# A change to a kernel

A Trainium2 kernel in raw Bass. Each change is traced through the code before it is run; then its result is given, and at the end why.

## The inputs

From the reference program:

~~~python
D_MODEL = 1024
BATCH = 1
SEQ = 1024
DEPTH = 2
CTX_LEN = 256
GRID_W = 64
MIX_W = D_MODEL
FOURIER_W = MIX_W // 4
FOURIER_GROUPS = 4
FOURIER_GD = FOURIER_W // FOURIER_GROUPS
POOL_W = MIX_W // 4
POOL_WINDOWS = (2, 4, 8, 16)
POOL_GD = POOL_W // len(POOL_WINDOWS)
ATTN_W = MIX_W - FOURIER_W - POOL_W
QK_DIM = 64
V_DIM = 2 * QK_DIM
N_HEADS = ATTN_W // V_DIM
QK_W = N_HEADS * 2 * QK_DIM
Q_BLOCK = 128
ROPE_THETA = 10000.0
EPS = 1e-6
A_OFF = 0
B_OFF = A_OFF + FOURIER_W
Q_OFF = B_OFF + POOL_W
K_OFF = Q_OFF + QK_W
V_OFF = K_OFF + QK_W
G_OFF = V_OFF + ATTN_W
IN_W = G_OFF + MIX_W
DEPTH_2 = 1
CHUNK = 64
SUB = 16
N_SUB = CHUNK // SUB
A_HEADS = 8
A_DK = 128
A_KEY = A_HEADS * A_DK
A_DV = D_MODEL // A_HEADS
B_HEADS = 4
B_KEY = D_MODEL // 2
B_DK = B_KEY // B_HEADS
B_DV = D_MODEL // B_HEADS
B_RANK = 16
B_GATE_NORM = 16.0
C_HEADS = 8
C_DK = 128
C_KEY = C_HEADS * C_DK
C_DV = D_MODEL // C_HEADS
C_CONV = 4
C_QKV = 2 * C_KEY + D_MODEL
D_FF = 4 * D_MODEL
def setup_inputs(seed=0):
    out = dict(first_inputs(seed))
    for name, value in second_inputs(seed + 1).items():
        if name != "x":
            out[name + "_2"] = value
    return out
def setup_inputs(seed=0):
    import zlib
    import numpy as np
    out = dict(_drawn_inputs(seed))
    spreads = {}
    factors = {'qk_norm_g': 8.0, 'lam_vecs': 2.81, 'subln_g': 3.789}
    for name, (base, spread) in spreads.items():
        noise = np.random.default_rng([zlib.crc32(name.encode()), seed]).standard_normal(out[name].shape)
        drawn = base * np.exp(spread * noise) if base else spread * noise
        out[name] = jnp.asarray(drawn.astype(out[name].dtype))
    for name, factor in factors.items():
        out[name] = (out[name] * factor).astype(out[name].dtype)
    return out
~~~

## The kernel

This version passes the check below. Parts that the changes do not touch are left out, as marked.

~~~python
from contextlib import ExitStack, contextmanager
import math
import concourse.bass as bass
import concourse.mybir as mybir
F32 = mybir.dt.float32
F32R = mybir.dt.float32r
ALU = mybir.AluOpType
ACT = mybir.ActivationFunctionType
AX = mybir.AxisListType
P = 128
D = 1024
KD = D // P
SEQ, CTX = 1024, 256
NT, NTC = SEQ // P, CTX // P
NTA = NT + NTC
DEPTH = 2
EPS = 1e-6
CH = 512
FW = 256
HEADS, QK, DV = 4, 64, 128
# ... lines 21 to 24 left out
FF = 4096
CK = 128
NCK = SEQ // CK
LEVELS = 7
# ... lines 29 to 41 left out
    before = nc.snapshot_sems()
# ... lines 43 to 45 left out
def modulations(C):
    nc, ins = C.nc, C.ins
# ... lines 48 to 50 left out
    with ExitStack() as st:
        sb = lambda n, s: st.enter_context(nc.sbuf_tensor(f"m_{n}", s, F32))
        sem = lambda n: nc.alloc_semaphore(f"m_{n}")
# ... lines 54 to 63 left out
        ps = st.enter_context(nc.psum_tensor("m_ps", [P, NB, CH], F32))
# ... lines 65 to 133 left out
        def _(act):
# ... lines 135 to 139 left out
            act.copy(C.narrow_hi[:], narrow[:]).then_inc(s_hi, 1)
        @block.tensor
        def _(pe):
            def turn(l):
                pe.wait_ge(s_ev, NCH * l + 4)
                if l == 0:
                    pe.wait_ge(s_id, 16)
                for j in range(16):
                    mm = pe.transpose(psT[:, l, j, :], mrow[:, l, j * P:(j + 1) * P], C.ident[0:2, 0:2])
                mm.then_inc(s_T, 1)
# ... lines 150 to 198 left out
def norm_transpose(C, tag, segs, first_loads):
    nc = C.nc
    with ExitStack() as st:
        sb = lambda n, s: st.enter_context(nc.sbuf_tensor(f"{tag}_{n}", s, F32))
        sem = lambda n: nc.alloc_semaphore(f"{tag}_{n}")
# ... lines 204 to 208 left out
        pt = st.enter_context(nc.psum_tensor(f"{tag}_pt", [P, 2, KD, P], F32))
# ... lines 210 to 227 left out
        def _(act):
            act.sem_inc(s_eA, 2)
            for (t0, m, r), n0 in zip(segs, bases):
                with act.Fori(0, m // 2) as i:
# ... lines 232 to 236 left out
                    for b in range(2):
# ... lines 238 to 243 left out
                        act.copy(part(C.hi, 0, t0 + 2 * i + b), full[:, b, 0:KD // 2]).then_inc(s_eA, 1)
# ... lines 245 to 292 left out
def norm_project(C, tag, x_in, norms, segs, gains=()):
    nc, ins = C.nc, C.ins
    NB = 8
    SG = 4
    KH = KD // 2
    with ExitStack() as st:
        sb = lambda n, s, dt=F32: st.enter_context(nc.sbuf_tensor(f"{tag}_{n}", s, dt))
        sem = lambda n: nc.alloc_semaphore(f"{tag}_{n}")
# ... lines 301 to 311 left out
        ps = st.enter_context(nc.psum_tensor(f"{tag}_ps", [P, NB, CH], F32))
# ... lines 313 to 320 left out
        s_st = [sem(f"stored{q}") for q in range(SG)]
# ... lines 322 to 340 left out
            per = len(s["tiles"]) if s["kind"] == "token" else 2 * (CH // P)
# ... lines 342 to 351 left out
        def _(pe):
# ... lines 353 to 358 left out
                            t = s["tiles"][j]
# ... lines 360 to 365 left out
            def turn(i):
                pe.wait_ge(s_xs, i + 1)
                if i > 0:
                    pe.wait_ge(s_pA, i)
                    pe.wait_ge(s_pD, i)
                for k in range(KD):
                    mm = pe.transpose(pt[:, k, :], xs[:, i % 2, k * P:(k + 1) * P], C.ident[:])
                mm.then_inc(s_T, 1)
# ... lines 374 to 436 left out
        def wait_taken(eng, s, i, u):
            gp = s["group"] * s["per"]
            eng.wait_ge(s_mm, s["n0"] + gp * i + u + 1)
            eng.wait_ge(s_st[u % SG], 16 * (s["n0"] // SG + (gp // SG) * i + u // SG + 1))
        @block.scalar
        def _(act):
            act.sem_inc(s_eA, NB // 2)
            def split(kh, c):
                act.wait_ge(s_raw[kh], 16 * (c + 1))
                act.copy(wh[:, kh], raw[:, kh]).then_inc(s_wh[kh], 1)
            def take(s, i, u):
                wait_taken(act, s, i, u)
                act.activation(stg[:, u % SG, :], ps[:, u, :], s["act"] or ACT.Copy, scale=0.5 if s["act"] == ACT.Tanh else 1.0).then_inc(s_eA if u % 2 == 0 else s_eD, 1)
# ... lines 450 to 456 left out
            def shape(i):
# ... lines 458 to 466 left out
                act.copy(part(C.hi, 0, t), full[:, i % 2, 0:KH]).then_inc(s_hA, 1)
# ... lines 468 to 478 left out
        def _(pool):
# ... lines 480 to 493 left out
            if gains:
                pool.wait_ge(s_on, 16 * len(gains))
# ... lines 496 to 545 left out
        def _(sp):
            for q in range(SG):
                sp.sem_inc(s_st[q], 16)
# ... lines 549 to 567 left out
            def step(s, i, b, target, chunk):
# ... lines 569 to 572 left out
                for j in range(s["per"]):
# ... lines 574 to 580 left out
                        t = s["tiles"][j]
# ... lines 582 to 585 left out
                    sp.dma_start(dst, stg[:, u % SG, :]).then_inc(s_st[u % SG], 16)
# ... lines 587 to 589 left out
            for q, s in enumerate(plan):
# ... lines 591 to 598 left out
            for q in range(SG):
                sp.wait_ge(s_st[q], 16 * (total // SG + 1))
def prepare(C, l):
    nc, ins = C.nc, C.ins
    last = l == DEPTH - 1
    tiles = NT if last else NTA
    NR = 3
    with ExitStack() as st:
# ... lines 607 to 613 stand in the diff
        wfb = sb("wfb", [P, 2, P])
# ... lines 615 to 621 stand in the diff
        rs = sb("rs", [P, 2, 16])
        nrm = sb("nrm", [P, 2, 2 * 512])
        t1 = sb("t1", [P, 2 * 512])
        gq = sb("gq", [P, 2, QK])
        cg = sb("cg", [P, 2, NT, QK])
        sg = sb("sg", [P, 2, NT, QK])
        ps = st.enter_context(nc.psum_tensor(f"f{l}_ps", [P, 8, CH], F32))
# ... lines 629 to 635 stand in the diff
        s_sq = sem("qk_squared")
        s_ms = sem("qk_sums")
        s_rs = sem("qk_rs")
# ... lines 639 to 642 left out
        s_ab = sem("ab_loaded")
        s_tab = sem("tables_loaded")
        s_z = sem("diagonals_zeroed")
        s_wd = sem("diagonals_loaded")
        s_wp = sem("w_pool_scaled")
        s_dft = [sem(f"dft_loaded{b}") for b in range(2)]
        s_dftc = sem("context_dft_loaded")
        s_g = sem("G_product")
        s_gc = sem("G_ready")
        s_y = sem("token_dft")
        s_yc = sem("token_dft_taken")
        s_p = sem("windows_done")
# ... lines 655 to 663 stand in the diff
        def _(sp):
            def load_qk(n):
                if n >= NR:
# ... lines 667 to 682 stand in the diff
                sp.dma_start(wfb[o:o + QK, g // 2, o:o + QK], ins["w_fourier"][l, g]).then_inc(s_wd, 16)
                sp.dma_start(wpb[o:o + QK, g // 2, o:o + QK], ins["w_pool"][l, g]).then_inc(s_wd, 16)
            sp.dma_start(gq[:].rearrange("p a b -> p (a b)"),
                         ins["qk_norm_g"][l].rearrange("a b -> (a b)").partition_broadcast(P)).then_inc(s_rope, 16)
            for q in range(2):
                for w in range(2):
                    sp.dma_start((cg, sg)[q][:, w], ins["t_rope"][q].rearrange("(t p) n -> p t n", p=P)).then_inc(s_rope, 16)
# ... lines 690 to 707 stand in the diff
                pe.wait_ge(s_n, n + 1)
                if n >= 2:
                    pe.wait_ge(s_tk, n - 1)
                for c in range(cols(n)[0] // P, 8):
# ... lines 712 to 724 stand in the diff
                pe.wait_ge(s_yc, UX + d - 1)
                for k in range(NTC):
                    mm = pe.matmul(py(d)[:, 0:CTX], ab[:, NT + k, c * P:(c + 1) * P], dftc[:, g, k, :], start=(k == 0), stop=(k == NTC - 1))
                mm.then_inc(s_y, 1)
            def windows(t):
# ... lines 730 to 735 stand in the diff
                    near += [(t - 1, 3)] * (t > a) + [(t + 1, 4)] * (t < z)
                    o = QK * (g % 2)
                    for q, (src, kind) in enumerate(near):
# ... lines 739 to 787 stand in the diff
                a, z = cols(n)
                act.wait_ge(s_raw[n % NR], 16 * (n // NR + 1))
                if n >= 2:
                    act.wait_ge(s_ms, n - 1)
                act.activation(sq[:, n % 2, a:z], raw[:, n % NR, a:z], ACT.Square).then_inc(s_sq, 1)
            def take_qk(n):
                act.wait_ge(s_T, n + 1)
                if cols(n)[0] == 0:
# ... lines 796 to 836 stand in the diff
            pool.memset(wpb[:], 0.0).then_inc(s_z, 1)
            def roots(n):
# ... lines 839 to 847 stand in the diff
                roots(n)
        @block.vector
        def _(dve):
# ... lines 851 to 899 left out
            for n in range(NTA):
                normed(n)
                if n + 2 < NTA:
                    sums(n + 2)
def attention_out(C, l, x_in, x_out):
    nc, ins = C.nc, C.ins
    SCALE = QK ** -0.5
    lam_init = 0.8 - 0.6 * math.exp(-0.3 * l)
    tiles = NT if l == DEPTH - 1 else NTA
    U = HEADS * tiles
    with ExitStack() as st:
        sb = lambda n, s: st.enter_context(nc.sbuf_tensor(f"a{l}_{n}", s, F32))
        sem = lambda n: nc.alloc_semaphore(f"a{l}_{n}")
        pr = sb("pr", [P, 2, 2, SEQ + CTX])
        df = sb("df", [P, SEQ + CTX])
        pT = sb("pT", [P, NTA, P])
# ... lines 916 to 918 left out
        sm = sb("sm", [P, 2, 2, 2])
        ri = sb("ri", [P, 2, 6])
        ms_ = sb("minus_scale", [P, 1])
# ... lines 922 to 927 stand in the diff
        sub = sb("sub", [P, DV])
        y = sb("y", [P, D])
        yT = sb("yT", [P, 2, KD, P])
# ... lines 931 to 933 left out
        ps = st.enter_context(nc.psum_tensor(f"a{l}_ps", [P, 8, CH], F32))
        scx = lambda m: ps[:, 2 * m:2 * m + 2, :].rearrange("p a b -> p (a b)")
        scc = lambda m: ps[:, 4, m * CTX:(m + 1) * CTX]
        tp = lambda r: ps[:, 5 + r, :]
        po = ps[:, 7, :]
        s_w = sem("w_loaded")
# ... lines 940 to 945 stand in the diff
        s_c = sem("first_map_context_done")
        s_s0 = sem("first_map_scores_done")
        s_s = sem("scores_done")
# ... lines 949 to 951 left out
        s_t = sem("turned")
        s_tc = sem("turned_taken")
        s_o = sem("pv_done")
        s_oc = sem("pv_taken")
# ... lines 956 to 958 left out
        s_y = sem("y_ready")
# ... lines 960 to 964 left out
        keys = lambda t: (0, NTA) if t < NT else (NT, NTC)
        batches = lambda t: [(i, min(4, keys(t)[1] - i)) for i in range(0, keys(t)[1], 4)]
        ring_T, ring_y, at = [0] * U, [0] * tiles, 0
        for n in range(HEADS * (tiles + 2)):
            t, h = unit(n)
            if h == 2 and 0 <= t - 1 < tiles:
                ring_y[t - 1] = at
                at += 2
            if n < U:
                ring_T[n] = at
                at += len(batches(t))
        def out_piece(t, h):
            return {3: (t - 1, 0, 0), 0: (t - 2, 0, 1), 1: (t - 2, 1, 0), 2: (t - 2, 1, 1)}[h]
        @block.sync
        def _(sp):
            def load(t):
# ... lines 981 to 986 stand in the diff
                sp.dma_start(xt[:, t % 2, :], x_in(t)).then_inc(s_x[t % 2], 16)
            def store_x(t):
                sp.wait_ge(s_xu, t + 1)
# ... lines 990 to 998 left out
            for t in range(tiles):
                if t + 2 < tiles:
                    load(t + 2)
                store_x(t)
                if t + 2 < tiles:
                    load_x(t + 2)
            for b in range(2):
                sp.wait_ge(s_xs[b], 16 * (tiles // 2))
        @block.tensor
        def _(pe):
            def scores(n):
# ... lines 1010 to 1012 left out
                lhs = lambda m: C.qT[m * QK:(m + 1) * QK, h, t * P:(t + 1) * P]
                rhs = lambda m, a, z: C.kT[m * QK:(m + 1) * QK, h, a:z]
                pe.matmul(scc(0), lhs(0), rhs(0, SEQ, SEQ + CTX), start=True, stop=True).then_inc(s_c, 1)
# ... lines 1016 to 1021 left out
                pe.matmul(scc(1), lhs(1), rhs(1, SEQ, SEQ + CTX), start=True, stop=True).then_inc(s_s, 1)
            def turn_y(t):
                pe.wait_ge(s_y, t + 1)
                for r in range(2):
                    if r == 0:
                        pe.wait_ge(s_tc, ring_y[t])
                    else:
                        pe.wait_ge(s_oc, min(U, HEADS * (t + 1) + 2))
# ... lines 1030 to 1032 left out
            def turn_probs(n, q):
# ... lines 1034 to 1037 left out
                turned = h == 2 and t >= 1
                if q == 0:
                    pe.wait_ge(s_d, n + 1)
                    if n > 0:
                        pe.wait_ge(s_tc, ring_T[n] - 1 if turned else ring_T[n])
                if q == 1 and n > 0:
                    pe.wait_ge(s_tc if turned else s_oc, ring_T[n] if turned else n)
# ... lines 1045 to 1049 left out
            def values(n):
# ... lines 1051 to 1053 left out
                if n > 0:
                    pe.wait_ge(s_oc, n)
# ... lines 1056 to 1058 left out
                mm.then_inc(s_o, 1)
# ... lines 1060 to 1088 left out
        def _(act):
# ... lines 1090 to 1101 left out
            def take_probs(n, q):
                first, count = batches(unit(n)[0])[q]
                act.wait_ge(s_t, ring_T[n] + q + 1)
                act.copy(pT[:, first:first + count, :].rearrange("p a b -> p (a b)"), tp(q % 2)[:, 0:count * P]).then_inc(s_tc, 1)
            def take_y(t):
                for r in range(2):
# ... lines 1108 to 1110 left out
                    act.copy(yT[:, t % 2, 4 * r:4 * r + 4, :].rearrange("p a b -> p (a b)"), tp(r)).then_inc(s_tc, 1)
            def silu(t):
                act.wait_ge(s_g[t % 2], 16 * (t // 2 + 1))
# ... lines 1114 to 1132 left out
        def _(dve):
# ... lines 1134 to 1153 left out
            def combine(n):
# ... lines 1155 to 1168 left out
                dve.scalar_tensor_tensor(df[:, 0:nk * P], pr[:, b, 1, z], ri[:, b, 2:3], pr[:, b, 0, z],
                                         ALU.mult, ALU.add).then_inc(s_d, 1)
            def take(n):
                t, h = unit(n)
                dve.wait_ge(s_o, n + 1)
                dve.tensor_scalar(oa[:, t % 2, h * DV:(h + 1) * DV], tp(1)[:, 0:P], ri[:, n % 2, 0:1], None, ALU.mult).then_inc(s_oc, 1)
# ... lines 1175 to 1178 left out
                dve.tensor_reduce(ms[:, t % 2, :], sq[:].rearrange("p (h n) -> p h n", h=HEADS), AX.X, ALU.add).then_inc(s_ms, 1)
            def gated(t):
                b = t % 2
# ... lines 1182 to 1188 stand in the diff
                dve.wait_ge(s_rs, t + 1)
                for h in range(HEADS):
                    c = slice(2 * FW + h * DV, 2 * FW + (h + 1) * DV)
                    e = dve.scalar_tensor_tensor(y[:, c], oa[:, b, h * DV:(h + 1) * DV], rs[:, b, h:h + 1], g[:, b, c],
                                                 ALU.mult, ALU.mult)
                e.then_inc(s_y, 1)
            def update(t, half):
# ... lines 1196 to 1199 left out
                dve.tensor_tensor(up[:], po, gate[:, 0 if t < NT else 1, c], ALU.mult).then_inc(s_up, 1)
# ... lines 1201 to 1208 left out
            for n in range(HEADS * (tiles + 2)):
# ... lines 1210 to 1229 left out
def small_projections(C):
    nc, ins = C.nc, C.ins
    BH = B_HEADS
    with ExitStack() as st:
        sb = lambda n, s: st.enter_context(nc.sbuf_tensor(f"s_{n}", s, F32))
        sem = lambda n: nc.alloc_semaphore(f"s_{n}")
        low = sb("low", [2 * RANK, SEQ])
        pl = st.enter_context(nc.psum_tensor("s_pl", [P, 2, CH], F32))
        pc = st.enter_context(nc.psum_tensor("s_pc", [P, NT, 2 * RANK], F32))
        pg = st.enter_context(nc.psum_tensor("s_pg", [P, 4, CH], F32))
# ... lines 1240 to 1242 left out
        s_g = sem("logits_done")
# ... lines 1244 to 1247 left out
        def _(pe):
# ... lines 1249 to 1254 left out
            for h in range(2):
                pe.wait_ge(s_lc, h + 1)
                for c in range(BH):
# ... lines 1258 to 1260 left out
                    pe.matmul(pg[:, c, :], C.wg[:, c * P:(c + 1) * P], low[0:RANK, h * CH:(h + 1) * CH],
                              start=True, stop=True).then_inc(s_g, 1)
# ... lines 1263 to 1268 left out
        def _(act):
            for h in range(2):
                for c in range(0, BH, 2):
                    act.wait_ge(s_g, BH * h + c + 1)
                    act.activation(C.gk[:, c, h * CH:(h + 1) * CH], pg[:, c, :], ACT.Identity, bias=C.bg[:, c:c + 1]).then_inc(s_gA, 1)
        @block.vector
        def _(dve):
# ... lines 1276 to 1278 left out
            for h in range(2):
                for c in range(1, BH, 2):
                    dve.wait_ge(s_g, BH * h + c + 1)
# ... lines 1282 to 1285 left out
def gated_linear(C):
    nc, ins = C.nc, C.ins
# ... lines 1288 to 1293 left out
    HALF = (LEVELS + 1) // 2
# ... lines 1295 to 1302 left out
    with ExitStack() as st:
        sb = lambda n, s: st.enter_context(nc.sbuf_tensor(f"g_{n}", s, F32))
        sem = lambda n: nc.alloc_semaphore(f"g_{n}")
# ... lines 1306 to 1318 left out
        S = sb("S", [P, 2, VB])
# ... lines 1320 to 1325 left out
        po = st.enter_context(nc.psum_tensor("g_po", [P, 2, CH], F32))
        pS = st.enter_context(nc.psum_tensor("g_pS", [P, CH], F32))
        s_tab = sem("tables_loaded")
        s_z = [sem(f"logits_loaded{b}") for b in range(2)]
# ... lines 1330 to 1342 left out
        s_o = sem("o_done")
        s_oc = sem("o_taken")
# ... lines 1345 to 1348 left out
        s_st = [sem(f"head_stored{b}") for b in range(2)]
        block = st.enter_context(nc.Block())
        at = lambda m: (m // NCK, m % NCK)
        upd = lambda m: UPD * (m // NCK) + m % NCK
        @block.sync
        def _(sp):
# ... lines 1355 to 1362 left out
            def load_z(n):
                sp.dma_start(z[:, n % 2, :], C.pt_dram[T_AF + n * P:T_AF + (n + 1) * P, :]).then_inc(s_z[n % 2], 16)
# ... lines 1365 to 1368 left out
            def store(n):
                dv = width(n)
                o_dram, j = (C.o_dram[0], n) if first(n) else (C.o_dram[1], n - A_HEADS)
                sp.wait_ge(s_on, n + 1)
                sp.dma_start(o_dram[:, j * dv:(j + 1) * dv].rearrange("(c p) n -> p c n", p=P),
                             o[:, n % 2, :, 0:dv]).then_inc(s_st[n % 2], 16)
            load_z(0)
            load(0)
            sp.dma_start(restart[:], ins["t_restart"]).then_inc(s_tab, 16)
            sp.dma_start(masks[:], ins["t_levels"]).then_inc(s_tab, 16)
# ... lines 1379 to 1382 left out
            for m in range(M):
# ... lines 1384 to 1390 left out
                if c == NCK - 1 and n + 2 < H:
                    sp.wait_ge(s_o, m + 1)
# ... lines 1393 to 1396 left out
            for b in range(2):
                sp.wait_ge(s_st[b], 16 * (H // 2))
        @block.scalar
        def _(act):
            def prepare(p, s):
                n, c0, c1 = parts[p]
                b, t, GS = n % 2, slice(c0 * CK, c1 * CK), 1.0 if first(n) else 1.0 / 16.0
                if s == 0:
                    if first(n):
                        act.wait_ge(s_z[b], 16 * (n // 2 + 1))
# ... lines 1407 to 1419 left out
                elif s == 2:
                    act.wait_ge(s_b, p + 1)
                    act.activation(el[:, b, c0:c1], bb[:, b].rearrange("p (c t) -> p c t", c=NCK)[:, c0:c1, CK - 1], ACT.Exp, scale=GS)
                    act.activation(X[:, b, LEVELS, t], bb[:, b, t], ACT.Exp, scale=GS).then_inc(s_exp, 1)
                else:
                    lev = LEVELS + 1 if s == 3 else s - 4
                    act.wait_ge(s_sub, (LEVELS + 1) * p + s - 2)
                    act.activation(X[:, b, lev, t], X[:, b, lev, t], ACT.Exp, scale=GS).then_inc(s_exp, 1)
            def take_k(m):
                act.wait_ge(s_kT, upd(m) + 1)
                act.copy(kd[:, m % 2], pk[:, 0:CK]).then_inc(s_kc, 1)
# ... lines 1431 to 1445 left out
            for m in range(M):
# ... lines 1447 to 1449 left out
                act.wait_ge(s_o, m + 1)
                if c == 0 and n >= 2:
                    act.wait_ge(s_st[n % 2], 16 * (n // 2))
                dv = width(n)
                act.activation(sq[:, m % 2, 0:dv], po[:, m % 2, 0:dv], ACT.Square, accum_out=ss[:, n % 2, c:c + 1])
                act.copy(o[:, n % 2, c, 0:dv], po[:, m % 2, 0:dv]).then_inc(s_oc, 1)
# ... lines 1456 to 1467 left out
        def _(dve):
            dve.wait_ge(s_tab, 32)
# ... lines 1470 to 1500 left out
            def mask(m):
                dve.wait_ge(s_A, m + 1)
                if m >= 2:
                    dve.wait_ge(s_o, m - 1)
                if first(at(m)[0]):
                    dve.tensor_tensor(am[:, m % 2], pa[:, m % 2], masks[:], ALU.mult).then_inc(s_am, 1)
                else:
                    dve.tensor_tensor(am[:, m % 2], pa[:, m % 2], masks[:], ALU.mult)
                    dve.drain()
                    dve.tensor_tensor(am[:, m % 2, 0:HALF], am[:, m % 2, 0:HALF], am[:, m % 2, HALF:2 * HALF], ALU.add).then_inc(s_am, 1)
# ... lines 1511 to 1538 left out
        def _(pool):
            def roots(n):
                pool.wait_ge(s_oc, NCK * (n + 1))
# ... lines 1542 to 1562 left out
        def _(pe):
# ... lines 1564 to 1578 left out
            for m in range(M):
# ... lines 1580 to 1590 left out
                if m >= 2:
                    pe.wait_ge(s_oc, m - 1)
# ... lines 1593 to 1600 left out
                mm.then_inc(s_o, 1)
def merge_out(C):
    nc, ins = C.nc, C.ins
    br = [N_AG, N_BG, N_CG]
    NJ = len(br)
    with ExitStack() as st:
        sb = lambda n, s: st.enter_context(nc.sbuf_tensor(f"y_{n}", s, F32))
        sem = lambda n: nc.alloc_semaphore(f"y_{n}")
# ... lines 1609 to 1618 left out
        pt = st.enter_context(nc.psum_tensor("y_pt", [P, 2, KD, P], F32))
        po = st.enter_context(nc.psum_tensor("y_po", [P, 2, 2, CH], F32))
# ... lines 1621 to 1623 left out
        s_y = sem("y_ready")
        s_T = sem("y_transposed")
        s_Tc = sem("yT_taken")
        s_o = sem("product_done")
# ... lines 1628 to 1632 left out
        def _(sp):
# ... lines 1634 to 1644 left out
            for t in range(NT):
                load_x(t)
                if t + 2 < NT:
                    sp.wait_ge(s_y, t + 1)
                    load(t + 2)
        @block.scalar
        def _(act):
            def take(t):
                if t >= 2:
                    act.wait_ge(s_o, 2 * (t - 1))
                act.wait_ge(s_T, t + 1)
                act.copy(yT[:, t % 2], pt[:, t % 2]).then_inc(s_Tc, 1)
            take(0)
            for t in range(NT):
                if t + 1 < NT:
                    take(t + 1)
                act.wait_ge(s_o, 2 * t + 2)
# ... lines 1662 to 1704 left out
        def _(pe):
            def turn(t):
                pe.wait_ge(s_y, t + 1)
                if t >= 2:
                    pe.wait_ge(s_Tc, t - 1)
                for k in range(KD):
                    mm = pe.transpose(pt[:, t % 2, k, :], y[:, t % 2, k * P:(k + 1) * P], C.ident[:])
                mm.then_inc(s_T, 1)
# ... lines 1713 to 1726 left out
def gated_delta(C):
    nc, ins = C.nc, C.ins
    H = C_HEADS
    NL = 2 * (LEVELS - 1)
    with ExitStack() as st:
        sb = lambda n, s: st.enter_context(nc.sbuf_tensor(f"d_{n}", s, F32))
        sem = lambda n: nc.alloc_semaphore(f"d_{n}")
# ... lines 1734 to 1736 left out
        turned = sb("turned", [P, LEVELS + 1, CK])
# ... lines 1738 to 1766 left out
        S = sb("S", [P, 2, CK])
# ... lines 1768 to 1772 left out
        ps = st.enter_context(nc.psum_tensor("d_ps", [P, 8, CH], F32))
# ... lines 1774 to 1780 left out
        s_st = [sem(f"head_stored{b}") for b in range(2)]
# ... lines 1782 to 1963 left out
        def _(dve):
# ... lines 1965 to 2056 left out
            for h in range(H):
# ... lines 2058 to 2064 left out
                for lev in range(1, LEVELS):
                    for hf in range(2):
                        dve.wait_ge(s["P"], NL * h + 2 * (lev - 1) + hf + 1)
                        dve.tensor_tensor(Pm[:, 4 * hf:4 * hf + 4], ps[:, 4 + hf].rearrange("p (c t) -> p c t", t=CK),
                                          turned[:, lev].unsqueeze(1).to_broadcast([P, 4, CK]), ALU.mult).then_inc(s["P_taken"], 1)
# ... lines 2070 to 2259 left out
def mlp(C, half, out):
    nc, ins = C.nc, C.ins
    FT = FF // P
    UC = FF // CH
# ... lines 2264 to 2266 left out
    with ExitStack() as st:
        sb = lambda n, s, dt=F32: st.enter_context(nc.sbuf_tensor(f"u{half}_{n}", s, dt))
        sem = lambda n: nc.alloc_semaphore(f"u{half}_{n}")
# ... lines 2270 to 2280 left out
        ps = st.enter_context(nc.psum_tensor(f"u{half}_ps", [P, 8, CH], F32))
        s_tab = sem("post_loaded")
# ... lines 2283 to 2288 left out
        s_r = sem("relu_ready")
# ... lines 2290 to 2299 left out
        def _(sp):
# ... lines 2301 to 2303 left out
            sp.dma_start(post[:], ins["ln_mlp_post_2"][0].partition_broadcast(P)).then_inc(s_tab, 16)
# ... lines 2305 to 2308 left out
            with sp.Fori(0, DL // 2) as i:
                for b in range(2):
                    sp.wait_ge(s_wl[b], UC + i)
# ... lines 2312 to 2324 left out
        def _(pe):
            pe.sem_inc(s_r, 8)
            with pe.Fori(0, UC // 2) as i:
                for a in range(2):
                    for kh in range(2):
                        pe.wait_ge(s_wl[kh], 2 * i + a + 1)
                        for c in range(4):
                            q = 4 * a + c
                            if kh == 0:
                                pe.wait_ge(s_r, 8 * i + q + 1)
# ... lines 2335 to 2343 left out
            pe.wait_ge(s_r, FT + 8)
            def down(i, first, last):
                for x in range(4):
                    b, k = x // 2, x % 2
                    if k == 0:
                        pe.wait_ge(s_wl[b], UC + i + 1)
# ... lines 2350 to 2390 left out
        def _(act):
            def weights(b, count):
                act.wait_ge(s_raw[b], 16 * count)
                act.copy(wh[:, b], raw[:, b]).then_inc(s_wh[b], 1)
            def take(n, q):
                act.wait_ge(s_up, n + 1)
                act.wait_ge(s_rf, n + 1)
                act.activation(r[:, q % 2], ps[:, q], ACT.Relu).then_inc(s_r, 1)
            def hidden(f, b):
                act.copy(uh[:, b], uT[:, ds(f, 1), :].rearrange("p a b -> p (a b)")).then_inc(s_uh, 1)
# ... lines 2401 to 2412 left out
        def _(dve):
# ... lines 2414 to 2417 left out
            def take(n, q):
                dve.wait_ge(s_r, n + 9)
# ... lines 2420 to 2426 left out
            dve.wait_ge(s_tab, 16)
# ... lines 2428 to 2434 left out
def second_block(C, out, x_in):
    nc, ins = C.nc, C.ins
    C.pt_dram = nc.dram_tensor("pt_dram", (T_C + 3 * D, SEQ), F32, kind="Internal").ap()
    C.pn_dram = nc.dram_tensor("pn_dram", (SEQ, N_M + 3 * D), F32, kind="Internal").ap()
    C.o_dram = [nc.dram_tensor(f"o{b}_dram", (SEQ, D), F32, kind="Internal").ap() for b in "abc"]
    with ExitStack() as s2:
        sb = lambda n, shape, dt=F32, k=s2: k.enter_context(nc.sbuf_tensor(n, shape, dt))
        spare = sb("spare", [P, KD * D])
        C.gk = spare[:, 0:B_HEADS * SEQ].rearrange("p (h t) -> p h t", h=B_HEADS)
        C.normed = spare[:, B_HEADS * SEQ:].rearrange("p (b c n) -> p b c n", b=2, c=NCK)
        C.relu = spare[:, KD * CH:KD * CH + 2 * CH].rearrange("p (b n) -> p b n", b=2)
        C.w_out = spare[:].rearrange("p (k n) -> p k n", k=KD)
        C.raw = spare[:, 0:KD * CH].rearrange("p (b n) -> p b n", b=2)
        C.ab = sb("ab2", [P, NT, 2 * C_HEADS])
        C.post = spare[:, KD * CH + 2 * CH:KD * CH + 2 * CH + D]
        with fresh_semaphores(nc):
            with ExitStack() as s3:
# ... lines 2452 to 2456 left out
                pt, pn = C.pt_dram, C.pn_dram
# ... lines 2458 to 2472 left out
        with fresh_semaphores(nc):
            C.s_raw = [[nc.alloc_semaphore(f"u{half}_raw{b}_loaded") for b in range(2)] for half in range(2)]
            C.s_out = nc.alloc_semaphore("rows_stored")
            C.scale = C.mlp_scale
# ... lines 2477 to 2482 left out
def tables():
    import numpy as np
    f = np.float32
    out = {"t_ident": np.eye(P, dtype=f)}
    for name, n in (("t_dft_x", SEQ), ("t_dft_c", CTX)):
        jk = np.outer(np.arange(n), np.arange(n)) % n
        ang = 2 * np.pi * jk / n
        out[name] = (np.stack([np.cos(ang), np.sin(ang)]) / np.sqrt(n)).astype(f)
    ang = 2 * np.pi * (np.outer(np.arange(QK), np.arange(QK)) % QK) / QK
    chan = np.zeros((2, P, P))
    for o in (0, QK):
# ... lines 2494 to 2499 stand in the diff
        full = np.zeros((L, L))
        for t in range(L):
            a, b = max(t - w // 2, 0), min(t + w - w // 2 - 1, L - 1)
            full[a:b + 1, t] = 1.0 / (b - a + 1)
        full -= np.eye(L)
        for kind, (r, c) in enumerate(((0, 0), (1, 1), (3, 3), (0, 1), (1, 0))):
            band[:, kind, g, :] = full[r * P:(r + 1) * P, c * P:(c + 1) * P]
    out["t_band"] = band.astype(f)
    t = np.arange(SEQ)
    half = QK // 2
    inv = (10000.0 ** (-np.arange(0, half, 2, dtype=f) / half)).astype(f)
    r, c = (t // 64).astype(f)[:, None] * inv, (t % 64).astype(f)[:, None] * inv
    ang = np.concatenate([r, r, c, c], axis=1).astype(np.float64)
    sign = np.tile(np.repeat([-1.0, 1.0], QK // 4), 2)
    out["t_rope"] = np.stack([np.cos(ang), np.sin(ang) * sign]).astype(f)
    i = np.arange(CK)
    lv = np.zeros((CK, LEVELS + 1, CK))
# ... lines 2517 to 2527 left out
def build(nc, ins, out):
    C = Shared()
    C.nc, C.ins = nc, ins
    C.x_dram = [nc.dram_tensor(f"x{l}_dram", (SEQ + CTX, D), F32, kind="Internal").ap() for l in range(DEPTH)]
# ... lines 2532 to 2536 left out
    C.p_dram = nc.dram_tensor("p_dram", (SEQ + CTX, INW), F32, kind="Internal").ap()
    with ExitStack() as st:
        sb = lambda n, s, k=st: k.enter_context(nc.sbuf_tensor(n, s, F32))
        C.ident = sb("ident", [P, P])
        C.minus_half = sb("minus_half", [P, 16])
        C.n_eps = sb("n_eps", [P, len(NORMED), 16])
        C.ones = sb("ones", [P, P])
        C.shifts = [sb(f"shift{l}", [P, 2, KD]) for l in range(DEPTH)]
        C.scales = [sb(f"scale{l}", [P, 2, KD]) for l in range(DEPTH)]
        C.neglams = [sb(f"neglam{l}", [P, 16])[:, 0:1] for l in range(DEPTH)]
        C.zero_shift = sb("zero_shift", [P, 2, KD])
        C.mix_scale = sb("mix_scale", [P, 2, KD])
        C.mlp_scale = sb("mlp_scale", [P, 2, KD])
        C.bg = sb("bg", [P, 16])
# ... lines 2551 to 2556 stand in the diff
        for l in range(DEPTH):
            last = l == DEPTH - 1
            C.shift, C.scale, C.neglam = C.shifts[l], C.scales[l], C.neglams[l]
            with fresh_semaphores(nc):
                with ExitStack() as s2:
                    C.hi = s2.enter_context(nc.sbuf_tensor(f"hi{l}", [P, KD, SEQ + CTX], F32R))
                    C.lo = s2.enter_context(nc.sbuf_tensor(f"lo{l}", [P, KD, SEQ + CTX], F32R))
                    w = ins["w_in"][l]
                    c = slice(K0, G0) if last else slice(0, INW)
                    norm_project(C, f"p{l}", x_of[l], [(0, NT, 0), (NT, NTC, 1)], [
# ... lines 2567 to 2573 stand in the diff
                    C.v_sb = sb(f"v{l}", [P, NTA, 512], s1)
                    attention_out(C, l, x_of[l], x_of[l + 1])
        second_block(C, out, x_of[DEPTH])
# ... lines 2577 to 2581 left out
def kernel(**inputs):
    import numpy as np
    import concourse.bacc as bacc
    from concourse.bass_utils import run_bass_kernel_spmd
    arrays = {n: np.ascontiguousarray(inputs[n]) for n in _INS}
    arrays.update(tables())
    nc = bacc.Bacc("TRN2", target_bir_lowering=False, num_devices=1)
    ins = {n: nc.dram_tensor(n, a.shape, F32, kind="ExternalInput").ap() for n, a in arrays.items()}
    out = nc.dram_tensor("out", (1, SEQ, D), F32, kind="ExternalOutput").ap()
# ... lines 2591 to 2593 left out
~~~

## The check

Each version is built for the chip and then run in the instruction-level simulator with its race detector on. The run must end, and the outputs must be finite and agree with the reference within bounds. A version can fail by a data race, a semaphore race, a deadlock, NaN or inf, wrong values, a read of memory that it has not written, or a refusal by the build. The simulator fills memory that was never written with NaN and refuses most reads of bytes that still belong to an earlier tile.

## Change 1, to the kernel above

~~~diff
--- before.py
+++ after.py
@@ -607,7 +607,13 @@
         sb = lambda n, s: st.enter_context(nc.sbuf_tensor(f"f{l}_{n}", s, F32))
         sem = lambda n: nc.alloc_semaphore(f"f{l}_{n}")
         ab = sb("ab", [P, tiles, 2 * FW])
+        mixf = sb("mixf", [P, tiles, 2 * FW])
         dft = sb("dft", [P, 2, NT, CH])
+        nyq = sb("nyq", [P, 1])
+        flip = sb("flip", [P, P])
+        G1n = sb("G1n", [P, 2, P])
+        ytx = sb("ytx", [P, 2, 2, CH + 1])
+        rev = sb("rev", [P, 2, FW])
         dftc = sb("dftc", [P, 2, NTC, CTX])
         chan = sb("chan", [P, 2, P])
         band = sb("band", [P, 5, 4, P])
@@ -615,7 +621,7 @@
         wpb = sb("wpb", [P, 2, P])
         psc = sb("psc", [P, 2, P])
         G = sb("G", [P, 2, 2, P])
-        yt = sb("yt", [P, 2, 2, tiles * P])
+        ytc = sb("ytc", [P, 2, 2, CTX])
         raw = sb("raw", [P, NR, 2 * 512])
         sq = sb("sq", [P, 2, 2 * 512])
         ss = sb("ss", [P, 2, 16])
@@ -629,7 +635,9 @@
         py = lambda d: ps[:, d % 2, :]
         pg = ps[:, 2, :].rearrange("p (g c n) -> p g c n", g=2, c=2)
         pp = lambda t: ps[:, 2 + t % 2, 0:2 * P].rearrange("p (c n) -> p c n", c=2)
-        po = lambda t: ps[:, 2 + t % 2, :]
+        po = lambda t: ps[:, 2 + at[t] % 2, :]
+        pn = lambda c: ps[:, 3, c:c + 1]
+        pr = lambda t: ps[:, t % 2, 0:FW]
         pt = lambda n: ps[:, 4 + 2 * (n % 2):6 + 2 * (n % 2), :].rearrange("p b (k n) -> p (b k) n", n=P)
         s_rope = sem("rope_loaded")
         s_raw = [sem(f"qk_loaded{b}") for b in range(NR)]
@@ -655,9 +663,15 @@
         s_pc = sem("windows_taken")
         s_o = sem("branch_out")
         s_oc = sem("branch_out_taken")
+        s_r = sem("turned_rows")
+        s_rc = sem("turned_rows_taken")
+        s_st = sem("rows_stored")
         block = st.enter_context(nc.Block())
-        order = [(h, g) for h in range(2) for g in range(2)]
-        UX, UC = 8, 0 if last else 4
+        UX, UC = 4, 0 if last else 4
+        HALF = NT // 2
+        outs = [0, 1, 4, 5, 2, 3, 6, 7] + list(range(NT, tiles))
+        at = {t: i for i, t in enumerate(outs)}
+        turned = [4, 5, 6, 7]
         def cols(n):
             return (512, 1024) if n >= NT and last else (0, 1024)
         @block.sync
@@ -667,16 +681,17 @@
                     sp.wait_ge(s_free, n - NR + 1)
                 a, z = cols(n)
                 sp.dma_start(raw[:, n % NR, a:z], C.p_dram[n * P:(n + 1) * P, Q0 + a:Q0 + z]).then_inc(s_raw[n % NR], 16)
-            def load_dft(q):
-                h, g = order[q]
-                if q >= 2:
-                    sp.wait_ge(s_y, 2 * (q - 1))
-                sp.dma_start(dft[:, q % 2], ins["t_dft_x"][g].rearrange("(k p) n -> p k n", p=P)[:, :, h * CH:(h + 1) * CH]).then_inc(s_dft[q % 2], 16)
+            def load_dft(g):
+                sp.dma_start(dft[:, g], ins["t_dft_x"][g].rearrange("(k p) n -> p k n", p=P)[:, :, 0:CH]).then_inc(s_dft[g], 16)
+            def store(t):
+                sp.wait_ge(s_oc, at[t] + 1)
+                sp.dma_start(C.mix_dram[t * P:(t + 1) * P, :], mixf[:, t, :]).then_inc(s_st, 16)
             load_qk(0)
             sp.dma_start(ab[:], C.p_dram[0:tiles * P, 0:2 * FW].rearrange("(t p) n -> p t n", p=P)).then_inc(s_ab, 16)
             load_dft(0)
             load_qk(1)
             sp.dma_start(chan[:], ins["t_chan"].rearrange("g p n -> p g n")).then_inc(s_tab, 16)
+            sp.dma_start(nyq[:], ins["t_nyq"]).then_inc(s_ab, 16)
             sp.wait_ge(s_z, 2)
             for g in range(4):
                 o = QK * (g % 2)
@@ -690,18 +705,16 @@
             load_qk(2)
             load_dft(1)
             sp.dma_start(band[:], ins["t_band"]).then_inc(s_tab, 16)
+            sp.dma_start(flip[:], ins["t_flip"]).then_inc(s_tab, 16)
             sp.dma_start(psc[:].rearrange("p a b -> p (a b)"), ins["pool_scale"][l].partition_broadcast(P)).then_inc(s_tab, 16)
             if not last:
                 for g in range(2):
                     sp.dma_start(dftc[:, g], ins["t_dft_c"][g].rearrange("(k p) n -> p k n", p=P)).then_inc(s_dftc, 16)
-            load_qk(3)
-            load_qk(4)
-            load_dft(2)
-            load_qk(5)
-            load_qk(6)
-            load_dft(3)
-            for n in range(7, NTA):
+            for n in range(3, NTA):
                 load_qk(n)
+            for t in outs:
+                store(t)
+            sp.wait_ge(s_st, 16 * tiles)
         @block.tensor
         def _(pe):
             def turn(n):
@@ -712,13 +725,15 @@
                     mm = pe.transpose(pt(n)[:, c, :], nrm[:, n % 2, c * P:(c + 1) * P], C.ident[:])
                 mm.then_inc(s_T, 1)
             def token_dft(d):
-                q, c = d // 2, d % 2
+                g, c = d // 2, d % 2
                 if c == 0:
-                    pe.wait_ge(s_dft[q % 2], 16 * (q // 2 + 1))
+                    pe.wait_ge(s_dft[g], 16)
                 if d >= 2:
                     pe.wait_ge(s_yc, d - 1)
                 for k in range(NT):
-                    mm = pe.matmul(py(d), ab[:, k, c * P:(c + 1) * P], dft[:, q % 2, k, :], start=(k == 0), stop=(k == NT - 1))
+                    mm = pe.matmul(py(d), ab[:, k, c * P:(c + 1) * P], dft[:, g, k, :], start=(k == 0), stop=(k == NT - 1))
+                    if g == 0:
+                        mm = pe.matmul(pn(c), ab[:, k, c * P:(c + 1) * P], nyq[:], start=(k == 0), stop=(k == NT - 1))
                 mm.then_inc(s_y, 1)
             def context_dft(d):
                 g, c = d // 2, d % 2
@@ -730,6 +745,8 @@
                 pe.wait_ge(s_gc, 1)
                 if t >= 2:
                     pe.wait_ge(s_pc, t - 1)
+                elif t == 1:
+                    pe.wait_ge(s_yc, 2)
                 a, z = (0, NT - 1) if t < NT else (NT, NTA - 1)
                 for g in range(4):
                     near = [(t, 0 if t == a else 2 if t == z else 1)]
@@ -739,49 +756,80 @@
                         mm = pe.matmul(pp(t)[o:o + QK, g // 2, :], ab[:, src, FW + g * QK:FW + (g + 1) * QK], band[:, kind, g, :],
                                        start=(q == 0), stop=(q == len(near) - 1))
                 mm.then_inc(s_p, 1)
+            def from_columns(out, lhs, factors):
+                for c in range(2):
+                    for g in range(2):
+                        mm = pe.matmul(out[:, c * P:(c + 1) * P], lhs(g, c), factors[g](c), start=(g == 0), stop=(g == 1))
+                return mm
+            plain = (lambda c: G[:, 0, c, :], lambda c: G[:, 1, c, :])
+            negated = (lambda c: G[:, 0, c, :], lambda c: G1n[:, c, :])
+            def turned_rows(t):
+                i = turned.index(t)
+                if i == 0:
+                    pe.wait_ge(s_z, 3)
+                    pe.wait_ge(s_yc, UX + UC)
+                elif i >= 2:
+                    pe.wait_ge(s_rc, i - 1)
+                k = SEQ - (t + 1) * P + 1
+                from_columns(pr(t), lambda g, c: ytx[:, g, c, k:k + P], negated).then_inc(s_r, 1)
             def branch_out(t):
-                if t < 2:
+                n = at[t]
+                if n < 2:
                     pe.wait_ge(s_pc, tiles)
                 else:
-                    pe.wait_ge(s_oc, t - 1)
+                    pe.wait_ge(s_oc, n - 1)
+                if t in turned:
+                    pe.wait_ge(s_rc, turned.index(t) + 1)
+                    pe.matmul(po(t)[:, 0:FW], flip[:], rev[:, t % 2, :], start=True, stop=True)
+                elif t < NT:
+                    from_columns(po(t), lambda g, c: ytx[:, g, c, t * P:(t + 1) * P], plain)
+                else:
+                    from_columns(po(t), lambda g, c: ytc[:, g, c, (t - NT) * P:(t - NT + 1) * P], plain)
                 for c in range(2):
-                    for g in range(2):
-                        pe.matmul(po(t)[:, c * P:(c + 1) * P], yt[:, g, c, t * P:(t + 1) * P], G[:, g, c, :],
-                                  start=(g == 0), stop=(g == 1))
-                for c in range(2):
-                    mm = pe.matmul(po(t)[:, FW + c * P:FW + (c + 1) * P], C.mixf[:, t, FW + c * P:FW + (c + 1) * P], wpb[:, c, :],
+                    mm = pe.matmul(po(t)[:, FW + c * P:FW + (c + 1) * P], mixf[:, t, FW + c * P:FW + (c + 1) * P], wpb[:, c, :],
                                    start=True, stop=True)
                 mm.then_inc(s_o, 1)
-            def gains():
-                pe.wait_ge(s_tab, 48)
-                pe.wait_ge(s_wd, 16 * 8)
-                for g in range(2):
-                    for c in range(2):
-                        mm = pe.matmul(pg[:, g, c, :], chan[:, g, :], wfb[:, c, :], start=True, stop=True)
-                mm.then_inc(s_g, 1)
-            pe.wait_ge(s_ab, 16)
-            for d in range(UX):
-                token_dft(d)
-                if d == 3:
-                    gains()
-                if d >= 1:
-                    turn(d - 1)
-            for t in range(NT):
+            pe.wait_ge(s_ab, 32)
+            token_dft(0)
+            token_dft(1)
+            turn(0)
+            token_dft(2)
+            turn(1)
+            token_dft(3)
+            pe.wait_ge(s_tab, 64)
+            pe.wait_ge(s_wd, 16 * 8)
+            for g in range(2):
+                for c in range(2):
+                    mm = pe.matmul(pg[:, g, c, :], chan[:, g, :], wfb[:, c, :], start=True, stop=True)
+            mm.then_inc(s_g, 1)
+            turn(2)
+            for t in range(4):
                 windows(t)
-            turn(UX - 1)
+            turn(3)
+            for t in range(4, NT):
+                windows(t)
+            turn(4)
             if not last:
                 pe.wait_ge(s_dftc, 32)
                 for d in range(UC):
                     context_dft(d)
                 for t in range(NT, NTA):
                     windows(t)
-            turn(UX)
+            turned_rows(4)
+            turned_rows(5)
+            turn(5)
             pe.wait_ge(s_wp, 1)
-            pe.wait_ge(s_yc, UX + UC)
-            for t in range(tiles):
+            for t in outs[0:4]:
                 branch_out(t)
-                if t == 3:
-                    turn(UX + 1)
+            turned_rows(6)
+            turned_rows(7)
+            for t in outs[4:6]:
+                branch_out(t)
+            turn(6)
+            for t in outs[6:]:
+                branch_out(t)
+            for n in range(7, NTA):
+                turn(n)
         @block.scalar
         def _(act):
             def squares(n):
@@ -796,41 +844,66 @@
                     act.copy(C.qT[:, :, n * P:(n + 1) * P], pt(n)[:, 0:4, :])
                 act.copy(C.kT[:, :, n * P:(n + 1) * P], pt(n)[:, 4:8, :]).then_inc(s_tk, 1)
             def take_dft(d):
-                (h, g), c = order[d // 2], d % 2
+                g, c = d // 2, d % 2
                 act.wait_ge(s_y, d + 1)
-                act.copy(yt[:, g, c, h * CH:(h + 1) * CH], py(d)).then_inc(s_yc, 1)
+                if g == 0:
+                    act.copy(ytx[:, g, c, CH:CH + 1], pn(c))
+                act.copy(ytx[:, g, c, 0:CH], py(d)).then_inc(s_yc, 1)
             def take_context_dft(d):
                 g, c = d // 2, d % 2
                 act.wait_ge(s_y, UX + d + 1)
-                act.copy(yt[:, g, c, SEQ:SEQ + CTX], py(d)[:, 0:CTX]).then_inc(s_yc, 1)
+                act.copy(ytc[:, g, c, :], py(d)[:, 0:CTX]).then_inc(s_yc, 1)
             def take_windows(t):
                 act.wait_ge(s_p, t + 1)
-                act.copy(C.mixf[:, t, FW:].rearrange("p (c n) -> p c n", c=2), pp(t)).then_inc(s_pc, 1)
+                act.copy(mixf[:, t, FW:].rearrange("p (c n) -> p c n", c=2), pp(t)).then_inc(s_pc, 1)
+            def take_turned(t):
+                act.wait_ge(s_r, turned.index(t) + 1)
+                if t >= 6:
+                    act.wait_ge(s_o, at[t - 2] + 1)
+                act.copy(rev[:, t % 2, :], pr(t)).then_inc(s_rc, 1)
             def take_out(t):
-                act.wait_ge(s_o, t + 1)
-                act.copy(C.mixf[:, t, :], po(t)).then_inc(s_oc, 1)
-            squares(0)
-            squares(1)
-            for d in range(UX):
-                squares(d + 2)
-                take_dft(d)
-                if d == 3:
-                    act.wait_ge(s_g, 1)
-                    act.copy(G[:], pg).then_inc(s_gc, 1)
-                if d >= 1:
-                    take_qk(d - 1)
-            for t in range(NT):
+                act.wait_ge(s_o, at[t] + 1)
+                act.copy(mixf[:, t, :], po(t)).then_inc(s_oc, 1)
+            def prepared(n):
+                if n + 3 < NTA:
+                    squares(n + 3)
+                take_qk(n)
+            for n in range(3):
+                squares(n)
+            take_dft(0)
+            take_dft(1)
+            prepared(0)
+            take_dft(2)
+            prepared(1)
+            take_dft(3)
+            act.wait_ge(s_g, 1)
+            act.activation(G1n[:], pg[:, 1], ACT.Copy, scale=-1.0)
+            act.copy(G[:], pg).then_inc(s_gc, 1)
+            prepared(2)
+            for t in range(4):
                 take_windows(t)
-            take_qk(UX - 1)
+            prepared(3)
+            for t in range(4, NT):
+                take_windows(t)
+            prepared(4)
             for d in range(UC):
                 take_context_dft(d)
             for t in range(NT, tiles):
                 take_windows(t)
-            take_qk(UX)
-            for t in range(tiles):
+            take_turned(4)
+            take_turned(5)
+            prepared(5)
+            for t in outs[0:4]:
                 take_out(t)
-                if t == 3:
-                    take_qk(UX + 1)
+            take_turned(6)
+            take_turned(7)
+            for t in outs[4:6]:
+                take_out(t)
+            prepared(6)
+            for t in outs[6:]:
+                take_out(t)
+            for n in range(7, NTA):
+                take_qk(n)
         @block.gpsimd
         def _(pool):
             pool.memset(wfb[:], 0.0).then_inc(s_z, 1)
@@ -839,9 +912,10 @@
                 a, z = cols(n)
                 pool.wait_ge(s_ms, n + 1)
                 inverse_root(C, pool, rs[:, n % 2, a // QK:z // QK], ss[:, n % 2, a // QK:z // QK], QK).then_inc(s_rs, 1)
+            pool.memset(ytx[:, 1, :, CH:CH + 1], 0.0).then_inc(s_z, 1)
             for n in range(2):
                 roots(n)
-            pool.wait_ge(s_tab, 48)
+            pool.wait_ge(s_tab, 64)
             pool.wait_ge(s_wd, 16 * 8)
             pool.tensor_tensor(wpb[:], wpb[:], psc[:], ALU.mult).then_inc(s_wp, 1)
             for n in range(2, NTA):
@@ -922,6 +996,7 @@
         oa = sb("oa", [P, 2, HEADS * DV])
         w = sb("w", [P, KD, D])
         g = sb("g", [P, 2, D])
+        mix = sb("mix", [P, 2, 2 * FW])
         sq = sb("sq", [P, HEADS * DV])
         ms = sb("ms", [P, 2, HEADS])
         rs = sb("rs", [P, 2, HEADS])
@@ -940,6 +1015,7 @@
         s_sub = sem("subln_loaded")
         s_gate = sem("mod_gates_loaded")
         s_g = [sem(f"gate_loaded{b}") for b in range(2)]
+        s_mix = [sem(f"branches_loaded{b}") for b in range(2)]
         s_x = [sem(f"x_loaded{b}") for b in range(2)]
         s_xs = [sem(f"x_stored{b}") for b in range(2)]
         s_v = sem("v_loaded")
@@ -981,6 +1057,7 @@
                 if t >= 2:
                     sp.wait_ge(s_y, t - 1)
                 sp.dma_start(g[:, t % 2, :], C.p_dram[t * P:(t + 1) * P, G0:INW]).then_inc(s_g[t % 2], 16)
+                sp.dma_start(mix[:, t % 2, :], C.mix_dram[t * P:(t + 1) * P, :]).then_inc(s_mix[t % 2], 16)
             def load_x(t):
                 if t >= 2:
                     sp.wait_ge(s_xs[t % 2], 16 * (t // 2))
@@ -1182,7 +1259,8 @@
                 dve.wait_ge(s_sg, t + 1)
                 if t > 0:
                     dve.wait_ge(s_t, ring_y[t - 1] + 2)
-                dve.tensor_tensor(y[:, 0:2 * FW], C.mixf[:, t, :], g[:, b, 0:2 * FW], ALU.mult)
+                dve.wait_ge(s_mix[b], 16 * (t // 2 + 1))
+                dve.tensor_tensor(y[:, 0:2 * FW], mix[:, b, :], g[:, b, 0:2 * FW], ALU.mult)
                 s = g[:, b, 2 * FW:D].rearrange("p (h n) -> p h n", h=HEADS)
                 dve.tensor_tensor(s, s, sub[:].unsqueeze(1).to_broadcast([P, HEADS, DV]), ALU.mult)
                 dve.drain()
@@ -2494,6 +2572,8 @@
         chan[0, o:o + QK, o:o + QK] = np.cos(ang) / np.sqrt(QK)
         chan[1, o:o + QK, o:o + QK] = -np.sin(ang) / np.sqrt(QK)
     out["t_chan"] = chan.astype(f)
+    out["t_nyq"] = ((1.0 - 2.0 * (np.arange(P) % 2)) / np.sqrt(SEQ)).astype(f)[:, None]
+    out["t_flip"] = np.ascontiguousarray(np.eye(P, dtype=f)[::-1])
     band = np.zeros((P, 5, 4, P))
     L = 4 * P
     for g, w in enumerate(WINDOWS):
@@ -2551,6 +2631,7 @@
         C.wg = sb("wg", [RANK, B_HEADS * P])
         C.narrow_hi = st.enter_context(nc.sbuf_tensor("narrow_hi", [P, KD, 2 * RANK], F32R))
         C.narrow_lo = st.enter_context(nc.sbuf_tensor("narrow_lo", [P, KD, 2 * RANK], F32R))
+        C.mix_dram = nc.dram_tensor("mix_dram", (SEQ + CTX, 2 * FW), F32, kind="Internal").ap()
         C.gate_dram = [nc.dram_tensor(f"gate{l}_dram", (2, D), F32, kind="Internal").ap() for l in range(DEPTH)]
         with fresh_semaphores(nc):
             modulations(C)
@@ -2567,7 +2648,6 @@
                                          dict(w=w, out=C.p_dram, kind="token", tiles=range(NT)),
                                          dict(w=w[:, c], out=C.p_dram[:, c], kind="token", tiles=range(NT, NTA))])
                 with ExitStack() as s1:
-                    C.mixf = sb(f"mixf{l}", [P, NTA, 2 * FW], s1)
                     C.qT = sb(f"qT{l}", [P, HEADS, SEQ + CTX], s1)
                     C.kT = sb(f"kT{l}", [P, HEADS, SEQ + CTX], s1)
                     prepare(C, l)
~~~

### Trace

1. The diff, in order.
- `prepare` buffers: adds `mixf`, `nyq`, `flip`, `G1n`, `ytx` [P,2,2,513], `rev`; `yt` becomes `ytc`.
- PSUM: `po` uses bank 2 + at[t] % 2, `pn(c)` bank 3 column c, `pr(t)` bank t % 2.
- Semaphores `s_r`, `s_rc`, `s_st`; `UX` 8 to 4; `outs`, `at`, `turned`.
- sync: half the DFT columns, `nyq` on `s_ab`, `flip` on `s_tab`, stores to `C.mix_dram`.
- tensor and scalar orders rewritten; gpsimd gains a memset of `ytx` and waits `s_tab` 64.
- `attention_out`: `mix` loaded from DRAM. Tables `t_nyq`, `t_flip`. `C.mix_dram` allocated; `C.mixf` dropped.

2. Mathematics. Does the symmetry hold? cos column SEQ-s equals cos column s, sin negates. For output row r = t*128+p, t>=4, source column is 1024-r. `k = SEQ - (t + 1) * P + 1`: t=4 gives 385, columns 385..512; t=7 gives 1..128. Row p' of `rev` is column k+p'; flipped p'=127-p gives column 1024-(t+1)128+1+127-p = 1024-128t-p. Correct. Column 512 is the Nyquist: cos(pi j)/sqrt(N) = (-1)^j/32; `nyq` alternates by partition, and 128 is even, so each k tile shares it. Sine there is 0, from the pool memset. `flip` is a symmetric reversal, so lhsT is immaterial. G1n = -G1. Values agree.

3. Bank 3 with `pn(0)` and `pn(1)`, interleaved with `py(d)` groups. Each `pn(c)` group starts with start=True at k=0. d=0 opens column 0 on bank 3 and closes at k=7; d=1 then opens column 1. Does the second start clear matter? The Trainium skill's PSUM page says first_mm clears bits, not data, over the bank; column 0 is complete, so its data stays. `py(0)` is bank 0 and the two groups interleave in different banks. No loss.

4. Bank collision on bank 3: PE writes `pn(1)` for d=1 while ACT reads `pn(0)` after `s_y >= 1`. Same bank, same quadrants, different columns. `token_dft(1)`: c=1, so no `s_dft` wait; d<2, so no `s_yc` wait. PE therefore proceeds from `token_dft(0)` into `token_dft(1)` with nothing waiting on ACT. ACT: `take_dft(0)` waits `s_y` 1, then `act.copy(ytx[:, g, c, CH:CH + 1], pn(c))` reads bank 3 at column 0, all 128 partitions. At that time PE is in d=1's k loop, writing `pn(1)` in bank 3 with every k. Does any line order them? `s_y` reaches 1 at the end of d=0; the d=1 matmuls follow at once. ACT before it does `squares(0..2)`, which wait on `s_raw` loads 0, 1 and 2. `load_qk(2)` is issued after the `s_z` wait and the 8 small loads, so ACT may reach `take_dft(0)` later than the end of d=1. That is timing, not order. After d=1, PE runs `turn(0)`, needing `s_n` 1, then `token_dft(2)` with `s_yc >= 1`, g=1, so no further `pn` writes.

5. Is the overlap closed by anything else? ACT's `squares(2)` has `act.wait_ge(s_ms, n - 1)`, i.e. `s_ms` >= 1, a vector count for the first tile; the vector depends on `s_sq`, never on `s_y`. So a path from PE's last `pn(1)` write to ACT's `pn(0)` read does not exist: `take_dft(0)` waits only for `s_y` 1. In the reverse direction PE in d=1 waits for no ACT count. The accesses to bank 3 are unordered. The Trainium skill's PSUM page states that a TensorE write and a ScalarE read in one bank and quadrant at once collide even at disjoint columns. Whether they coincide depends on timing: PE's d=0 and d=1 start after `ab`, `nyq` and `dft[0]` land (2 MiB for `dft[0]`, behind up to 2.5 MiB of `ab`), while ACT's third square needs `raw[2]`, queued behind the eight small diagonal loads, and one vector sum. `raw[2]` and the small tables are far smaller than `dft[0]`, but come after it in issue order.

6. Other bank 2 and 3 uses. `pg` in bank 2 is written by gains after d=3, `windows(0)` waits `s_gc`. `windows(1)` writes bank 3: `elif t == 1: pe.wait_ge(s_yc, 2)` covers both `pn` reads, since ACT completes in its queue order. Closed.

7. `pr(t)` banks 0,1: `turned_rows(4)` waits `s_yc` UX+UC = 8 (or 4 when last), so `py` banks are free, and `s_z` 3 covers the memset. i=2 waits `s_rc` 1, i=3 waits 2. `take_turned(6)` waits `s_o` at[4]+1 = 3 before rewriting `rev[0]`; `take_turned(7)` waits at[5]+1 = 4. PE issues `outs[0:4]` before `turned_rows(6)`, so that ends. `turned_rows(5)` needs no wait on bank 1. Two column groups in one `pr` bank run one after the other, each closed before the next opens.

8. `branch_out` reads `mixf[:, t, FW:]` while ACT copies whole rows of another t; `take_out(t)` overwrites t after `s_o`. n<2 waits `s_pc` tiles, n>=2 waits `s_oc` n-1. In `branch_out` for turned t, `rev` is waited for by `s_rc` index+1. Fine. `flip` is covered by `s_tab` 64 (chan, flip, band, psc: 4 x 16), waited on by PE.

9. Order for deadlock. ACT: `prepared(0)` does squares(3), needing `raw[3]`, `s_ms` 2; `load_qk(3)` needs `s_free` 1, supplied from the vector after tile 0, whose roots come from the pool. Pool `roots(0)`, `roots(1)` precede its `s_tab` wait, and sync issues those loads before `load_qk(3)`. `take_qk(0)` needs `turn(0)`, issued before `token_dft(2)`, which needs only `s_yc` 1. Vector runs sums(n+2) after normed(n), matching squares(n+3) after tile n. `turn(n)` waits `s_tk` n-1, satisfied in order. `s_z` wait 2 on sync precedes the third increment or is met by any two: pool increments run in order wfb, wpb, ytx, so 2 means the first two given in-order completion.

10. Stores: `store(t)` waits `s_oc`, all loads issued first; the final `s_st` wait is 16 * tiles = 160 at l=0, before the next phase loads `mix`. For l=1 tiles=8. `s_mix[b]` counts 16 per load in order, two buffers; `load(t)` for t>=2 waits `s_y` t-1, after the `mix` read in `gated(t-2)`. Closed.

11. Space: `ab` 20 KiB, `mixf` 20, `dft` 32; `yt` of 20 KiB gives way to 8.2 plus 4, and the `C.mixf` slot of 20 KiB leaves. Growth is under 4 KiB in `prepare`; the total cannot be formed from the printed lines. In `attention_out`, +4 against -20.

12. Weighing: values, waits and order elsewhere close. What remains is bank 3 at d=1: PE writing `pn(1)` with ACT reading `pn(0)` ordered by nothing printed. If the checker judges order by bank, it fails at the first layer; if by bytes, or by actual coincidence where the third square holds ACT past d=1, it may pass. The forecast is a data race, as a PSUM bank conflict, with that uncertainty.

Verdict before the run: it fails with a data race (chance of passing: 42 in 100).

### Result

The version failed with a data race.

~~~text
PsumBankConflict: PSUM bank conflict (core 0): Activation READ(f0_ps) and the earlier PE WRITE(f0_ps) both use PSUM bank 3, partitions 0-31, and nothing orders them: the earlier instruction is PE instruction #1672 and engine Activation is only synchronized with PE instructions through #1664.
Prior Instruction I-1917 :  PE Matmult out=[dt.float32@f0_ps_set+1537:[[4096, 128], [1, 1]]] in=[dt.float32@f0_nyq_set:[[1, 128], [1, 1]], dt.float32@f0_ab_set+1664:[[5120, 128], [1, 128]]] start_tensor_calc=False stop_tensor_calc=False tile_size=(128, 128) tile_position=(0, 0) 
Current Instruction I-2278 : ACT TensorCopy wait:S[f0_token_dft]>=1 out=[dt.float32@f0_ytx_set+512:[[2052, 128], [1, 1]]] in=[dt.float32@f0_ps_set+1536:[[4096, 128], [1, 1]]] 
~~~

## Trying a fix

Steps 4 and 5 found it. The Activation read at offset 1536 is `pn(0)`, waiting `f0_token_dft` >= 1; the PE write at 1537 is `pn(1)`, instruction #1672 against #1664. Both columns must be read after `s_y` 2, before `s_yc` 2.

~~~diff
--- before.py
+++ after.py
@@ -847,6 +847,7 @@
                 g, c = d // 2, d % 2
                 act.wait_ge(s_y, d + 1)
-                if g == 0:
-                    act.copy(ytx[:, g, c, CH:CH + 1], pn(c))
+                if d == 1:
+                    for e in range(2):
+                        act.copy(ytx[:, 0, e, CH:CH + 1], pn(e))
                 act.copy(ytx[:, g, c, 0:CH], py(d)).then_inc(s_yc, 1)
             def take_context_dft(d):
~~~

After `s_y` 2 PE has written both `pn` columns, and its next write in bank 3 is `windows(1)`, behind `s_yc` 2. No count changes, so no new deadlock appears. Column 0 keeps its data through the second start, as the four groups of `pg` in bank 2 do. The remaining risk is a later fault or a value error that the first stop hid. Chance of passing: 87 in 100.

The patched version passed the check.

The run bears out the forecast: the one moved read closes the fault, and no later fault or wrong value showed. The patched version was not run on a chip. It gives up only the overlap of the `pn(0)` copy with `token_dft(1)`. "Both columns must be read after `s_y` 2" overstates: a `pe.wait_ge(s_yc, 1)` ahead of `token_dft(1)` would also order the pair, holding back that whole product.

## Why change 1 failed

The deciding rule is the Trainium skill's PSUM page: a TensorE write and a ScalarE read in one bank and quadrant at once collide even at disjoint columns. Before the change only `py` was in use here, in alternating banks with `pe.wait_ge(s_yc, d - 1)` before each reuse. On a chip the pair does harm when the two accesses overlap: `PSUM_COLLISION` and wrong read data.

The trace in hindsight. The forecast was right. Steps 4 and 5 decided it, and the passing run of the patched version showed no further fault in the rest of the change.

Step 11 is false in "Growth is under 4 KiB in `prepare`". At l=0 `ytx` is 8208 bytes per partition and `ytc` 4096, against 20480 for `yt`; `mixf` replaces `C.mixf` evenly; `flip`, `G1n`, `rev` and `nyq` add 512 + 1024 + 2048 + 4. Space falls by 4588 bytes, before any padding. Its "8.2" for `ytx` is 8.02 KiB.

Step 9 is false in saying that `token_dft(2)` "needs only `s_yc` 1". There `c` is 0 and `g` is 1, so it also runs `pe.wait_ge(s_dft[g], 16)`. Sync issues `load_dft(1)` before `load_qk(3)`, its first load that waits on `s_free`, so the omission does no harm.

The timing talk in steps 4 and 5 was an estimate. The result settles step 12's doubt: disjoint bytes did not excuse the pair.

To carry over. When a change puts a PSUM result beside another in one bank, check that each engine's reads and writes of the one are ordered against the other engines' reads and writes of the other, by bank and quadrant and not by column.
